# A change to a kernel

A Trainium2 kernel in Tile. Each change is traced through the code before it is run; then its result is given, and at the end why.

## The inputs

From the reference program:

~~~python
D_MODEL = 1024
BATCH = 1
SEQ = 512
DEPTH = 2
CHUNK = 64
Q_BLOCK = 128
HEAD_DIM = 64
A_HEADS = D_MODEL // HEAD_DIM
A_KV_HEADS = 4
IDX_HEADS = 8
IDX_DIM = 64
TOPK_MAX = 256
B_HEADS = D_MODEL // HEAD_DIM
D_FF = 4 * D_MODEL
ROPE_THETA = 10000.0
EPS = 1e-6
N_A = DEPTH // 2
N_B = DEPTH - N_A
A_Q = A_HEADS * HEAD_DIM
A_KV = A_KV_HEADS * HEAD_DIM
A_QI = IDX_HEADS * IDX_DIM
A_IN = A_Q + 2 * A_KV + A_QI + IDX_DIM + IDX_HEADS
A_SPLITS = [A_Q, A_Q + A_KV, A_Q + 2 * A_KV, A_Q + 2 * A_KV + A_QI, A_Q + 2 * A_KV + A_QI + IDX_DIM]
B_QK = B_HEADS * HEAD_DIM
B_KV_IN = 2 * B_QK + B_HEADS
N_MIXERS = 2
N_ATTN_LAYERS = (DEPTH + N_MIXERS - 1) // N_MIXERS
N_GMLP_LAYERS = DEPTH // N_MIXERS
N_HEADS = D_MODEL // HEAD_DIM
N_KV_HEADS = N_HEADS // 4
KV_GROUP = N_HEADS // N_KV_HEADS
Q_WIDTH = N_HEADS * HEAD_DIM
KV_WIDTH = N_KV_HEADS * HEAD_DIM
QKV_WIDTH = Q_WIDTH + 2 * KV_WIDTH
ROPE_PAIRS_AXIS = HEAD_DIM // 4
GRID_W = 64
GMLP_FFN = 6 * D_MODEL
N_MOD = 6
def setup_inputs(seed=0):
    out = dict(first_inputs(seed))
    for name, value in second_inputs(seed + 1).items():
        if name != "x":
            out[name + "_2"] = value
    return out
def setup_inputs(seed=0):
    import zlib
    import numpy as np
    out = dict(_drawn_inputs(seed))
    spreads = {}
    factors = {'g_attn_a': 3.299,
     'g_kv': 8.0,
     'g_attn_b': 8.0,
     'g_mlp': 4.682,
     'g_final': 5.289,
     'norm1_g_2': 2.997,
     'attn_q_norm_g_2': 8.0,
     'attn_k_norm_g_2': 8.0,
     'gmlp_b_in_2': 63.414,
     'gmlp_ln_g_2': 40.637,
     'gmlp_ln_b_2': 200.0,
     'gmlp_b_s_2': 43.427,
     'norm2_g_2': 8.0}
    for name, (base, spread) in spreads.items():
        noise = np.random.default_rng([zlib.crc32(name.encode()), seed]).standard_normal(out[name].shape)
        drawn = base * np.exp(spread * noise) if base else spread * noise
        out[name] = __import__('jax').numpy.asarray(drawn.astype(out[name].dtype))
    for name, factor in factors.items():
        out[name] = (out[name] * factor).astype(out[name].dtype)
    return out
~~~

## The kernel

This version passes the check below. Parts that the changes do not touch are left out, as marked.

~~~python
import heapq
import math
from contextlib import ExitStack, contextmanager
from itertools import zip_longest
import numpy as np
import concourse.bass as bass
import concourse.tile as tile
from concourse import mybir
F32 = mybir.dt.float32
F32R = mybir.dt.float32r
AF = mybir.ActivationFunctionType
ALU = mybir.AluOpType
AX = mybir.AxisListType
PSUM = bass.MemoryType.PSUM
P = 128
S = 512
D = 1024
HALVES = slice(0, S // 2), slice(S // 2, S)
KD = D // P
NB = S // P
DFF = 4 * D
HD = 64
FAR = 1.0e30
FILL = -3.0e38
LARGE = 3.0e38
GONE = -3.4e38
EPS = 1e-6
V_GA, V_GM0, V_GKV, V_GB, V_GM1, V_GF = 0, 8, 16, 24, 32, 40
V_N1, V_N2 = (48, 64), (56, 72)
V_C = 80
V_ADAB = (88, 136)
V_BIN = 184
V_BS = 208
V_QG, V_KG = 224, 226
NV = 228
class View:
    def __init__(self, tile_, steps=(), box=None, flat=True):
        self.tile, self.steps = tile_, steps
        self.box = box if box is not None else (0, tile_.shape[0], 0, tile_.cols)
        self.flat = flat
# ... lines 41 to 60 left out
    def rearrange(self, *a, **k):
        return View(self.tile, self.steps + (("rearrange", a, k),), self.box, False)
    def to_broadcast(self, *a):
        return View(self.tile, self.steps + (("to_broadcast", a, {}),), self.box, False)
    def bitcast(self, *a):
        return View(self.tile, self.steps + (("bitcast", a, {}),), self.box, self.flat)
    def real(self):
        r = self.tile.place()
        for name, a, k in self.steps:
            r = getattr(r, name)(*a, **k)
        return r
    @property
    def size(self):
        return self.box[3] - self.box[2]
class VTile:
    def __init__(self, pool, tag, shape, dt, bufs, name):
        self.pool, self.tag, self.shape, self.dt, self.bufs, self.name = pool, tag, list(shape), dt, bufs, name
        self.cols = math.prod(shape[1:])
        self.writes, self.reads = [], []
        self.left = 0
        self.made = None
        self.index = None
        self.sums = set()
    def place(self):
        if self.made is None:
            p = self.pool
            tag, bufs = (self.tag, self.bufs) if p.shared is None else ("all", p.shared + len(p.slots))
            self.made = p.real().tile(self.shape, self.dt, tag=tag, name=self.name, bufs=bufs)
        return self.made
class VPool:
    def __init__(self, sched, name, bufs, space, before, below):
        self.sched, self.name, self.bufs, self.space = sched, name, bufs, space
        self.before = before
        self.below = below
        self.left = 0
        self.shared = None
        self.open_ = None
        self.slots = {}
    def real(self):
        return self.sched.open_pool(self)
LATENCY = {
# ... lines 102 to 106 left out
class Op:
    __slots__ = ("i", "eng", "name", "args", "kw", "dur", "prio", "preds", "succs", "tiles", "outs", "start", "wait", "pools", "extra", "out")
class Engine:
    def __init__(self, sched, name):
        self.sched, self.name = sched, name
    def __getattr__(self, name):
        return lambda *a, **k: self.sched.record(self.name, name, a, k)
def _overlap(a, b):
    return a[0] < b[1] and b[0] < a[1] and a[2] < b[3] and b[2] < a[3]
def _inside(a, b):
    return b[0] <= a[0] and a[1] <= b[1] and b[2] <= a[2] and a[3] <= b[3]
class Sched:
    def __init__(self, tc):
        self.tc, self.nc = tc, tc.nc
        self.ops, self.pools, self.stack, self.shut = [], [], [], []
        self.bias = 0
        self.gate = None
        self.chain = ExitStack()
        self.live = []
        for e in ("tensor", "vector", "scalar", "gpsimd", "sync"):
            setattr(self, e, Engine(self, e))
    @contextmanager
    def tile_pool(self, name, bufs=1, space=None):
        p = VPool(self, name, bufs, space, list(self.shut), list(self.stack))
        self.pools.append(p)
        self.stack.append(p)
        yield p
        self.stack.pop()
        self.shut.append(p)
    def tile(self, pool, tag, shape, dt, bufs, name):
        bufs = bufs or pool.bufs
        t = VTile(pool, tag, shape, dt, bufs, name)
        q = pool.slots.setdefault(tag, {"free": bufs, "next": 0, "n": 0, "wait": {}, "used": 0})
        t.index, q["n"] = q["n"], q["n"] + 1
        return View(t)
    @contextmanager
    def later(self, n):
        self.bias += n
        yield
        self.bias -= n
    @contextmanager
    def after(self):
        self.gate = len(self.ops) - 1
        yield
        self.gate = None
# ... lines 152 to 188 left out
        o.dur, o.extra = self.cost(o, outs, ins)
# ... lines 190 to 193 left out
        ps = any(x.tile.pool.space is not None for x in ins)
# ... lines 195 to 220 left out
    def order(self):
        ops = self.ops
# ... lines 223 to 232 left out
        def push(t, kind, x):
            nonlocal seq
            seq += 1
            heapq.heappush(ev, (t, seq, kind, x))
        def fits(o):
# ... lines 238 to 241 left out
            for t in o.outs:
# ... lines 243 to 245 left out
                if q["next"] != t.index or not room(t.pool, q):
                    q["wait"].setdefault(t.index, []).append(o)
                    return False
            return True
        def room(p, q):
            if not q["free"]:
                return False
            return p.shared is None or not q["used"] or p.shared > sum(max(0, x["used"] - 1) for x in p.slots.values())
        def wake(p, q):
            for q in [q] if p.shared is None else p.slots.values():
                if room(p, q):
                    for o in q["wait"].pop(q["next"], ()):
                        heapq.heappush(ready[o.eng], (o.prio, o.i, o))
# ... lines 259 to 262 left out
        while ev:
# ... lines 264 to 274 left out
            while again:
                again = False
                for e, heap in ready.items():
                    while heap and busy[e] <= now:
# ... lines 279 to 307 left out
                        for s in o.succs:
                            left[s.i] -= 1
                            s.wait = max(getattr(s, "wait", 0.0), done if e == "sync" else end + LATENCY.get((e, s.eng), 130))
                            if not left[s.i]:
                                push(max(s.wait, now), 0, s)
# ... lines 313 to 325 left out
    def open_pool(self, p):
        if p.open_ is None:
# ... lines 328 to 336 left out
            guard = self.tc.tile_pool(name=p.name, bufs=1, reuse_waits="tile", **kw)
# ... lines 338 to 340 left out
    def emit(self):
        res = self.order()
        real = lambda x: x.real() if isinstance(x, View) else x
        for p in self.pools:
            if not p.before:
                self.open_pool(p)
        with self.tc.manual_schedule():
            for o in res:
                args = [real(x) for x in o.args]
                kw = {k: real(x) for k, x in o.kw.items()}
                getattr(getattr(self.nc, o.eng), o.name)(*args, **kw)
                for p in o.pools:
                    p.left -= 1
        while self.live:
            self.live.pop()[1].__exit__(None, None, None)
class Norm:
    def __init__(self, net, gs, sh, twice=False):
        self.net, self.gs, self.sh, self.twice = net, gs, sh, twice
        self.cols = [None, V_GF] if twice else [None]
        self.acc = self.part = None
        if twice:
            self.r = net.small("rf")
    def add(self, k, c=slice(0, S)):
        net, nc = self.net, self.net.nc
        if self.acc is None:
# ... lines 366 to 370 left out
        for a, col in zip(self.acc, self.cols):
# ... lines 372 to 380 left out
            if k:
                nc.vector.tensor_tensor(a[:, c], a[:, c], sq, ALU.add)
    def split(self, c):
        net, nc = self.net, self.net.nc
        b0 = c.start // P
        ps = net.po()
        n = 2 * P
        for j, a in enumerate(self.acc):
            for i in range(2):
                f = n + 4 * j + 2 * i
                nc.tensor.matmul(ps[:, f : f + 2], a[:, (b0 + i) * P : (b0 + i + 1) * P], net.ones, start=True, stop=True)
        ms, r = net.t(net.np_, "ms", [P, 2]), net.t(net.np_, "r", [P, 2])
        nc.vector.tensor_scalar(ms, ps[:, n : n + 4 : 2], 1.0 / D, EPS, ALU.mult, ALU.add)
        if self.twice:
            m2 = net.t(net.np_, "m2", [P, 2])
            nc.vector.tensor_scalar(m2, ms, EPS, 1.0, ALU.mult, ALU.mult)
            nc.vector.scalar_tensor_tensor(m2, ps[:, n + 4 : n + 8 : 2], 1.0 / D, m2, ALU.mult, ALU.add)
            nc.gpsimd.tensor_tensor(r, m2, net.mhalf[:, :2], ALU.pow)
            with net.sched.later(1000):
                nc.gpsimd.tensor_tensor(self.r[:, b0 : b0 + 2], ms, net.mhalf[:, :2], ALU.pow)
        else:
            nc.gpsimd.tensor_tensor(r, ms, net.mhalf[:, :2], ALU.pow)
        for i in range(2):
            nc.tensor.transpose(ps[:, i * P : (i + 1) * P], r[:, i : i + 1].to_broadcast([P, P]), net.ident)
        for k in range(KD):
            g, s = self.gs[:, k : k + 1], self.sh[:, k : k + 1]
            if k % 2 == 0:
                pair = net.t(net.np_, "y", [P, S])
            y = pair[:, HALVES[k % 2]]
            nc.vector.scalar_tensor_tensor(y, net.h[k][:, c], g, ps[:, :n], ALU.mult, ALU.mult)
            if k % 2 == 0:
                nc.scalar.activation(self.xh[k][:, c], y, AF.Identity, bias=s)
                nc.vector.scalar_tensor_tensor(self.xl[k][:, c], y, s, self.xh[k][:, c].bitcast(F32), ALU.add, ALU.subtract)
            else:
                nc.scalar.activation(y, y, AF.Identity, bias=s)
                net.split(self.xh[k][:, c], self.xl[k][:, c], y, nc.gpsimd)
class Net:
    def __init__(self, ctx, tc, I, out, stop=None):
        self.sched = self.nc = self.tc = Sched(tc)
        self.I, self.out, self.stop = I, out, stop
        self.n = 0
        self.low = None
        pool = lambda name, **kw: ctx.enter_context(self.sched.tile_pool(name, **kw))
        self.pp = pool("pp", space=PSUM)
        self.pp.shared = 4
        self.per = pool("per")
        self.wp = pool("wp", bufs=3)
        self.xp = pool("xp")
        self.np_ = pool("np", bufs=2)
    def name(self, s):
        self.n += 1
        return f"{s}_{self.n}"
    def t(self, pool, tag, shape, dt=F32, bufs=None):
        return self.sched.tile(pool, tag, shape, dt, bufs, self.name(tag))
    def bank(self, tag):
        return self.t(self.pp, tag, [P, S], F32, {"mm": 3, "lg": 3, "tp": 3, "po": 2}[tag])
    def mm(self):
        return self.bank("mm")
    def lg(self):
        return self.bank("lg")
    def tp(self):
        return self.bank("tp")
    def po(self):
        return self.bank("po")
    def split(self, hi, lo, x, eng=None):
        self.nc.scalar.activation(hi, x, AF.Copy)
        eng = eng or self.nc.vector
        eng.tensor_tensor(lo, x, hi.bitcast(F32), ALU.subtract)
    def weight(self, src, n):
        w = self.t(self.wp, "wr", [P, 1024], bufs=2)
        self.nc.sync.dma_start(w[:, :n], src)
        wh = self.t(self.wp, "wh", [P, 1024], F32R)
        wl = self.t(self.wp, "wl", [P, 1024], F32R)
        if self.low is None:
            self.split(wh[:, :n], wl[:, :n], w[:, :n])
        else:
            for f in (0, n // 2):
                c = slice(f, f + n // 2)
                self.split(wh[:, c], wl[:, c], w[:, c], self.low)
        return wh, wl
    def mul3(self, ps, ah, al, bh, bl, first, last):
        mm = self.nc.tensor.matmul
        mm(ps, ah, bh, start=first, stop=False)
        mm(ps, ah, bl, start=False, stop=False)
        mm(ps, al, bh, start=False, stop=last)
    def fm(self, src, xh, xl, w=None):
        kk = len(xh)
        wh, wl = w or self.weight(src.rearrange("p k n -> p (k n)"), kk * P)
        ps = self.mm()
        for k in range(kk):
            c = slice(k * P, (k + 1) * P)
            self.mul3(ps, wh[:, c], wl[:, c], xh[k], xl[k], k == 0, k == kk - 1)
        return ps
    def tm(self, src, xh, xl, evac, banks=("mm", "mm", "lg", "tp")):
        u, _, kk, n = src.shape
        ps = [self.bank(x) for x in banks]
        for j in range(u):
            wh, wl = self.weight(src[j].rearrange("p k n -> p (k n)"), kk * n)
            for b in range(NB):
                tb = slice(b * P, (b + 1) * P)
                for q in range(kk):
                    k = j * kk + q
                    c = slice(q * n, (q + 1) * n)
                    mm = self.nc.tensor.matmul
                    mm(ps[b][:, :n], xh[k][:, tb], wh[:, c], start=k == 0, stop=False)
                    mm(ps[b][:, :n], xh[k][:, tb], wl[:, c], start=False, stop=False)
                    mm(ps[b][:, :n], xl[k][:, tb], wh[:, c], start=False, stop=k == KD - 1)
        for b in range(NB):
            evac(b, ps[b][:, :n])
# ... lines 490 to 498 left out
        ps = self.po()
# ... lines 500 to 502 left out
    def small(self, tag):
        return self.t(self.np_, tag, [P, NB])
    def rms(self):
        nc = self.nc
        ms, r = self.small("ms"), self.small("r")
        nc.vector.tensor_scalar(ms, self.squares(), 1.0 / D, EPS, ALU.mult, ALU.add)
        nc.gpsimd.tensor_tensor(r, ms, self.mhalf[:, :NB], ALU.pow)
        return r, self.spread(r)
    def spread(self, r):
        nc = self.nc
        ps = self.po()
        for b in range(NB):
            nc.tensor.transpose(ps[:, b * P : (b + 1) * P], r[:, b : b + 1].to_broadcast([P, P]), self.ident)
        rb = self.t(self.np_, "y", [P, S])
        nc.scalar.activation(rb, ps, AF.Copy)
        return rb
    def xtiles(self):
        xh = [self.t(self.xp, f"xh{k}", [P, S], F32R) for k in range(KD)]
        xl = [self.t(self.xp, f"xl{k}", [P, S], F32R) for k in range(KD)]
        return xh, xl
    def split_gain(self, col):
        xh, xl = self.xtiles()
        for k in range(KD):
            g = self.vec[:, col + k : col + k + 1]
            self.nc.scalar.activation(xh[k], self.h[k], AF.Copy, scale=g)
            self.nc.vector.scalar_tensor_tensor(xl[k], self.h[k], g, xh[k].bitcast(F32), ALU.mult, ALU.subtract)
        return xh, xl
    def residual(self, k, ps, gate=None, c=slice(0, S)):
        h = self.h[k][:, c]
        if gate is None:
            self.nc.vector.tensor_tensor(h, ps[:, c], h, ALU.add)
        else:
            self.nc.vector.scalar_tensor_tensor(h, ps[:, c], gate[:, k : k + 1], h, ALU.mult, ALU.add)
    def last(self, src, xh, xl, gate, norm):
        kk = len(xh)
        if norm is None:
            for k in range(KD):
                self.residual(k, self.fm(src[k], xh, xl), gate)
            return
        for k in range(KD - 3):
            self.residual(k, self.fm(src[k], xh, xl), gate)
            norm.add(k)
        ks = range(KD - 3, KD)
        ws = [self.weight(src[k].rearrange("p k n -> p (k n)"), kk * P) for k in ks]
        ps = [self.mm() for _ in ks]
        for c in HALVES:
            for k, (wh, wl), p in zip(ks, ws, ps):
                for q in range(kk):
                    w = slice(q * P, (q + 1) * P)
                    self.mul3(p[:, c], wh[:, w], wl[:, w], xh[q][:, c], xl[q][:, c], q == 0, q == kk - 1)
                self.residual(k, p, gate, c)
                norm.add(k, c)
            norm.split(c)
    def first(self, src, xh, xl):
        self.low = self.nc.gpsimd
        ws = [self.weight(s.rearrange("p k n -> p (k n)"), D) for s in src]
        self.low = None
        ps = [self.mm() for _ in src]
        for c in HALVES:
            for t in ((0, 1), (2,)):
                for q in range(KD):
                    w = slice(q * P, (q + 1) * P)
                    for i in t:
                        self.mul3(ps[i][:, c], ws[i][0][:, w], ws[i][1][:, w], xh[q][:, c], xl[q][:, c], q == 0, q == KD - 1)
        return ps
    def mlp(self, xh, xl, w_up, w_down, rb=None, gate=None, side=None, norm=None):
        nc = self.nc
        with self.tc.tile_pool(name=self.name("mlp"), bufs=2) as mp:
            side = None if side is None else side(mp)
            tiles = 0
            def step():
                nonlocal tiles
                tiles += 1
                if side is not None and tiles % 8:
                    next(side, None)
# ... lines 578 to 603 left out
    def rope(self, pool, ps, cos, sin, eng, n=P, q=None, ceng=None):
        nc = self.nc
        if q is None:
            q = self.t(pool, "q", [P, S], bufs=3)
        for a in range(0, P, n):
            nc.scalar.activation(q[a : a + n], ps[0:n], AF.Copy)
        rot = self.t(pool, "rot", [P, S])
        for a in range(0, P, 32):
            b = a ^ 32
            nc.sync.dma_start(rot[a : a + 32], q[b : b + 32])
        (ceng or nc.vector).tensor_tensor(q, q, cos, ALU.mult)
        eng.tensor_tensor(rot, rot, sin, ALU.mult)
        eng.tensor_tensor(q, q, rot, ALU.add)
        return q
    def stacks(self, pool, tag, s, bufs=None):
        nc = self.nc
        a = self.t(pool, tag, [P, S], F32R, bufs)
        b = self.t(pool, tag, [P, S], F32R, bufs)
        nc.scalar.activation(a[0:64], s[0:64], AF.Copy)
        nc.vector.tensor_tensor(a[64:128], s[0:64], a[0:64].bitcast(F32), ALU.subtract)
        nc.scalar.activation(b[64:128], s[64:128], AF.Copy)
        nc.vector.tensor_tensor(b[0:64], s[64:128], b[64:128].bitcast(F32), ALU.subtract)
        return a, b
    def doubles(self, pool, tag, s, scale):
        nc = self.nc
        res = []
        for f in (0, 64):
            src = s[f : f + 64]
            hh = self.t(pool, tag + "h", [P, S], F32R, 4)
            ll = self.t(pool, tag + "l", [P, S], F32R, 4)
            for g in (f, 64 - f):
                nc.scalar.activation(hh[g : g + 64], src, AF.Copy, scale=scale)
            nc.vector.scalar_tensor_tensor(ll[f : f + 64], src, scale, hh[f : f + 64].bitcast(F32), ALU.mult, ALU.subtract)
            nc.scalar.activation(ll[64 - f : 128 - f], ll[f : f + 64].bitcast(F32), AF.Copy)
            res.append((hh, ll))
        return res
    def softmax(self, pool, npr, lhs, rhs, W, masks, extra, rows, sums, h):
        nc = self.nc
        pr = self.t(pool, "pr", [P, sum(W.values())], bufs=npr)
        mn = self.t(pool, "mn", [P, NB], bufs=4)
        f = 0
        for n, (i, L) in enumerate(W.items()):
            ps = self.lg()
            tb = slice(i * P, (i + 1) * P)
            ops = [(a[:, tb], b[:, :L]) for a, b in zip(lhs, rhs)]
            if extra is not None:
                ops.append((extra[0], extra[1][:, :L]))
            for j, (a, b) in enumerate(ops):
                nc.tensor.matmul(ps[:, :L], a, b, start=j == 0, stop=j == len(ops) - 1)
            p = pr[:, f : f + L]
            f += L
            x = slice(i, i + 1)
            nc.vector.tensor_tensor_reduce(p, ps[:, :L], masks[i][:, :L], 1.0 if rows is None else rows[i], LARGE, ALU.add, ALU.min, mn[:, x])
            nc.scalar.activation(p, p, AF.Exp, bias=mn[:, x], scale=-1.0, accum_out=sums[:, 2 * n + h : 2 * n + h + 1])
        return pr
    def inverses(self, pool, sums, n):
        nc = self.nc
        m = 2 * n
        rs = self.t(pool, "rs", [P, m])
        nc.vector.reciprocal(rs, sums)
        wide = self.t(pool, "top", [P, m * HD], bufs=1)
        nc.scalar.activation(wide.rearrange("p (a d) -> p a d", a=m), rs.rearrange("p (a o) -> p a o", o=1).to_broadcast([P, m, HD]), AF.Copy)
        ps = self.po()
        for b in range(n):
            nc.tensor.transpose(ps[:, b * P : (b + 1) * P], wide[:, b * P : (b + 1) * P], self.ident)
        return ps[:, : n * P]
    def turned(self, pool, nth, pr, W, b):
        nc = self.nc
        n = len(W) * P
        tp = self.tp()
        f = g = 0
        c = None
        for i, L in W.items():
            if b * P < L:
                c = g if c is None else c
                nc.tensor.transpose(tp[:, g : g + P], pr[:, f + b * P : f + (b + 1) * P], self.ident)
            f, g = f + L, g + P
        c = slice(c, n)
        th = self.t(pool, "th", [P, n], F32R, nth)
        tl = self.t(pool, "tl", [P, n], F32R, nth)
        self.split(th[:, c], tl[:, c], tp[:, c])
        return th, tl, c
    def heads(self, pool, npr, nth, lhs, rhs, v, o, masks=None, extra=(None, None), causal=True, rows=(None, None), blocks=range(NB), narrow=False):
        nc = self.nc
        n = len(blocks) * P
        W = {i: (i + 1) * P if causal else S for i in blocks}
        keys = range(max(W.values()) // P)
        sums = self.t(pool, "sums", [P, 2 * len(blocks)])
        both = self.t(pool, "o", [P, n], bufs=1)
        for h in range(2):
            pr = self.softmax(pool, npr, lhs[h], rhs[h], W, masks, extra[h], rows[h], sums, h)
            po = self.po()
            for b in keys:
                th, tl, c = self.turned(pool, nth, pr, W, b)
                if narrow:
                    for x, (part, y) in enumerate(((0, th), (0, tl), (64, th))):
                        nc.tensor.matmul(po[0:64, c], v[h][b][:, part : part + 64], y[:, c], start=b == 0 and x == 0, stop=b == keys[-1] and x == 2)
                else:
                    nc.tensor.matmul(po[:, c], v[h][b], th[:, c], start=b == 0, stop=False)
                    nc.tensor.matmul(po[:, c], v[h][b], tl[:, c], start=False, stop=b == keys[-1])
            r = slice(64 * h, 64 * h + 64)
            if narrow:
                nc.scalar.activation(both[r], po[0:64, :n], AF.Copy)
            else:
                top = self.t(pool, "top", [P, n], bufs=1)[0:64]
                nc.scalar.activation(top, po[0:64, :n], AF.Copy)
                nc.vector.tensor_tensor(both[r], po[64:128, :n], top, ALU.add)
        nc.vector.tensor_tensor(both, self.inverses(pool, sums, len(blocks)), both, ALU.mult)
        self.split(o[0][:, :n], o[1][:, :n], both)
    def attn_out(self, o, w, gate=None, norm=None):
        self.last([w[k] for k in range(KD)], [x[0] for x in o], [x[1] for x in o], gate, norm)
    def half_out(self, w, o, c):
        for k in range(KD):
            wh, wl = self.weight(w[k].rearrange("p k n -> p (k n)"), D)
            ps = self.mm()
            for q, (oh, ol) in enumerate(o):
                n = slice(q * P, (q + 1) * P)
                self.mul3(ps[:, c], wh[:, n], wl[:, n], oh[:, : S // 2], ol[:, : S // 2], q == 0, q == KD - 1)
            self.residual(k, ps, None, c)
    def two(self, pool, tag, bufs):
        return [self.t(pool, tag, [P, S], F32R, bufs) for _ in range(2)]
    def layer_a(self, first):
        nc, I, tc = self.nc, self.I, self.tc
        NST = 16
# ... lines 728 to 731 left out
        with ExitStack() as c1:
            pool = c1.enter_context(tc.tile_pool(name="a", bufs=2))
            cos = self.t(pool, "cos", [P, S], bufs=1)
            sin = self.t(pool, "sin", [P, S], bufs=1)
            nc.sync.dma_start(cos, I["rope_a"][0])
            nc.sync.dma_start(sin, I["rope_a"][1])
            nc.vector.tensor_tensor(cos, cos, rb, ALU.mult)
            nc.vector.tensor_tensor(sin, sin, rb, ALU.mult)
# ... lines 740 to 745 left out
            with tc.tile_pool(name="ai", bufs=2) as ip:
                def evac_v(b, ps):
                    x = ps[:, 0:256].rearrange("p (n d) -> p n d", n=4)
                    nc.scalar.activation(v[b][:, :, 0:64], x, AF.Copy, scale=r[:, b : b + 1])
                    nc.vector.scalar_tensor_tensor(v[b][:, :, 64:128], x, r[:, b : b + 1], v[b][:, :, 0:64].bitcast(F32), ALU.mult, ALU.subtract)
# ... lines 751 to 762 left out
                def scores(hh, q):
                    for i in range(1, NB):
                        L = (i + 1) * P
                        ps = self.lg()
                        a = q[:, i * P : (i + 1) * P]
                        nc.tensor.matmul(ps[:, :L], a, kih[:, :L], start=True, stop=False)
                        nc.tensor.matmul(ps[:, :L], a, kil[:, :L], start=False, stop=True)
                        rl = self.t(ip, "rl", [P, S], bufs=3)
                        nc.scalar.activation(rl[:, :L], ps[:, :L], AF.Relu)
# ... lines 772 to 776 left out
                for j in range(4):
                    s = self.rope(pool, self.fm(I["w_qi"][j], xh, xl), cos, sin, nc.vector, q=spare())
                    for hf, q in enumerate(self.stacks(pool, "st", s, NST)):
                        scores(2 * j + hf, q)
                def top(i):
                    nc.gpsimd.memset(sc[i][0:64, i * P + 64 : (i + 1) * P], FILL)
                    for _ in range(16):
                        m8 = self.t(ip, f"m8{i}", [P, 8], bufs=2)
                        nc.vector.max(m8, sc[i])
                        nc.vector.match_replace(sc[i], m8, sc[i], GONE)
                        yield
                    nc.vector.tensor_scalar(sc[i], sc[i], GONE, FAR, ALU.is_gt, ALU.mult)
                kd, qs, o0 = [], [], []
                for _ in top(1):
                    pass
                for j in range(2):
                    s = self.rope(pool, self.fm(I["w_k_a"][j], xh, xl), cos, sin, nc.gpsimd)
                    kd += self.doubles(pool, "kd", s, -0.125)
                self.tm(I["w_v_a"], xh, xl, evac_v)
                def attend(p, j, o, npr, nth, blocks, narrow):
                    self.heads(p, npr, nth, [(q, q) for q in qs[j]], [kd[j // 2]] * 2, [[x[:, j // 2, :] for x in v]] * 2, o, masks, blocks=blocks, narrow=narrow)
                for j in range(KD):
                    s = self.rope(pool, self.fm(I["w_q_a"][j], xh, xl), cos, sin, nc.gpsimd, ceng=nc.gpsimd)
                    qs.append(self.stacks(pool, "st", s, NST))
                    o0.append([self.t(pool, "o", [P, S // 2], F32R, 16) for _ in range(2)])
                    attend(ip, j, o0[j], 3, 3, (0, 1), True)
                for _ in zip_longest(top(2), top(3)):
                    pass
            w = [I["w_o_a"][k] for k in range(KD)]
            with tc.tile_pool(name="aa", bufs=2) as ap:
# ... lines 807 to 809 left out
                for j in range(KD):
                    o1.append(self.two(pool, "st", NST))
                    attend(ap, j, o1[j], 4, 3, (2, 3), False)
                self.low = None
                self.half_out(w, o1, HALVES[1])
    def layer_b(self):
        nc, I, tc = self.nc, self.I, self.tc
        NST = 16
        xh, xl = self.split_gain(V_GKV)
        r, rb = self.rms()
        with ExitStack() as c1:
            pool = c1.enter_context(tc.tile_pool(name="b", bufs=1))
            vf = [self.t(pool, f"v{b}", [P, 16, HD], bufs=1) for b in range(NB)]
            bf = self.t(pool, "bf", [P, 16], bufs=1)
            nc.sync.dma_start(bf, I["b_f"].to_broadcast([P, 16]))
            esel = self.t(pool, "esel", [P, 16], F32R, 1)
            nc.scalar.activation(esel, self.esel, AF.Copy)
            cst = self.t(pool, "cst", [P, S], F32R, 1)
            cm = self.t(pool, "cm", [P, S], bufs=1)
            nc.sync.dma_start(cm, I["causal"])
            masks = [cm[:, S - (i + 1) * P : S] for i in range(NB)]
            z = self.t(pool, "z", [P, NB, 16], bufs=1)
            def evac_f(b, ps):
                nc.vector.scalar_tensor_tensor(z[:, b, :], ps[:, 256:272], r[:, b : b + 1], bf, ALU.mult, ALU.add)
                evac_v(0)(b, ps)
            def evac_v(g):
                def f(b, ps):
                    x = ps[:, 0:256].rearrange("p (n d) -> p n d", n=4)
                    nc.scalar.activation(vf[b][:, 4 * g : 4 * g + 4, :], x, AF.Copy, scale=r[:, b : b + 1])
                return f
            self.tm(I["w_vf_b"], xh, xl, evac_f)
            ks = []
            for j in range(KD):
                ps = self.fm(I["w_k_b"][j], xh, xl)
                s = self.t(pool, "s", [P, S])
                nc.vector.scalar_tensor_tensor(s, ps, -0.125, rb, ALU.mult, ALU.mult)
                ks += list(self.stacks(pool, "ks", s, NST))
            with tc.tile_pool(name="bc", bufs=1) as bp:
                e = self.t(bp, "e", [P, NB, 16])
                nc.vector.scalar_tensor_tensor(e, z, -1.0, z, ALU.mult, ALU.max)
                nc.scalar.activation(e, e, AF.Exp, scale=-1.0)
                nc.scalar.activation(e, e, AF.Ln, bias=1.0)
                nc.vector.scalar_tensor_tensor(e, z, 0.0, e, ALU.min, ALU.subtract)
                lh = self.t(bp, "lh", [P, NB, 16], F32R)
                ll = self.t(bp, "ll", [P, NB, 16], F32R)
                self.split(lh, ll, e)
                traw = self.t(bp, "traw", [P, S + 3 * P])
                nc.sync.dma_start(traw, I["tri"])
                tri = self.t(bp, "tri", [P, S + 3 * P], F32R)
                nc.scalar.activation(tri, traw, AF.Copy)
                ps = self.po()
                for b in range(NB):
                    t = tri[:, (NB - 1 - b) * P : (NB - 1 - b) * P + S]
                    nc.tensor.matmul(ps[0:16, :], lh[:, b, :], t, start=b == 0, stop=False)
                    nc.tensor.matmul(ps[0:16, :], ll[:, b, :], t, start=False, stop=b == NB - 1)
                zero = self.t(bp, "zero", [P, S])
                nc.gpsimd.memset(zero, 0.0)
                nc.scalar.activation(cst, zero, AF.Copy)
                nc.scalar.activation(cst[0:16], ps[0:16], AF.Copy)
                nc.vector.tensor_tensor(cst[32:48], ps[0:16], cst[0:16].bitcast(F32), ALU.subtract)
            for g in range(3):
                self.tm(I["w_v_b"][g], xh, xl, evac_v(g + 1))
            xh, xl = self.split_gain(V_GB)
            with tc.tile_pool(name="ba", bufs=2) as ap:
                o = []
                qs, vs = [], []
                for j in range(KD + 1):
                    if j < KD:
                        with self.sched.later(50 if j else 0):
                            self.low = nc.gpsimd
                            ps = self.fm(I["w_q_b"][j], xh, xl)
                            self.low = None
                            s = self.t(pool, "s", [P, S])
                            nc.vector.tensor_tensor(s, ps, rb, ALU.mult)
                            qs.append([])
                            for hf in range(2):
                                d = self.t(ap, "qd", [P, S])
                                nc.sync.dma_start(d[0:64], s[64 * hf : 64 * hf + 64])
                                nc.sync.dma_start(d[64:128], s[64 * hf : 64 * hf + 64])
                                qh = self.t(ap, "qh", [P, S], F32R, 4)
                                ql = self.t(ap, "ql", [P, S], F32R, 4)
                                self.split(qh, ql, d, nc.gpsimd)
                                qs[j].append((qh, ql))
                            vs.append([])
                            for b in range(NB):
                                x = vf[b][:, 2 * j : 2 * j + 2, :]
                                y = self.t(ap, f"vs{b}", [P, 2, P], F32R, 2)
                                self.split(y[:, :, 0:64], y[:, :, 64:128], x)
                                vs[j].append(y)
                    if j == 0:
                        continue
                    j -= 1
                    o.append(self.two(pool, "ks", NST))
                    sel = [esel[:, h : h + 1].to_broadcast([P, P]) for h in (2 * j, 2 * j + 1)]
                    rhs = [(ks[h], ks[h]) for h in (2 * j, 2 * j + 1)]
                    self.heads(ap, 3, 3, qs[j], rhs, [[y[:, h, :] for y in vs[j]] for h in range(2)], o[j], masks, [(x, cst) for x in sel])
                self.attn_out(o, I["w_o_b"])
    def layer_c(self, x, gate, norm):
        nc, I, tc = self.nc, self.I, self.tc
        xh, xl = x.xh, x.xl
        *kps, q0 = self.first([I["w_k_c"][0], I["w_k_c"][1], I["w_q_c"][0]], xh, xl)
        with self.sched.after(), self.sched.later(2000):
            rb = self.spread(x.r)
            for k in range(KD):
                g = self.vec[:, V_GF + k : V_GF + k + 1]
                nc.vector.scalar_tensor_tensor(self.h[k], self.h[k], g, rb, ALU.mult, ALU.mult)
        with ExitStack() as c1:
            pool = c1.enter_context(tc.tile_pool(name="c", bufs=2))
            tab = {}
            for w, col in (("q", V_QG), ("k", V_KG)):
                for m in range(2):
                    a = self.t(pool, f"tab{w}{m}", [P, S], bufs=1)
                    nc.sync.dma_start(a, I["rope_c"][m])
                    nc.gpsimd.tensor_scalar(a, a, self.vec[:, col + m : col + m + 1], 1.0, ALU.mult, ALU.mult)
                    tab[w, m] = a
            v = [self.t(pool, f"v{b}", [P, 4, P], F32R, 1) for b in range(NB)]
            bd = self.t(pool, "bd", [P, 2], bufs=1)
            zero = self.t(pool, "zero", [P, S], bufs=1)
            nc.gpsimd.memset(zero, 0.0)
            nc.gpsimd.memset(bd, 0.0)
            nc.gpsimd.memset(bd[0:64, 0:1], 1.0)
            nc.gpsimd.memset(bd[64:128, 1:2], 1.0)
            def inverse(ps, st):
                sq = self.t(pool, "sqh", [P, S], bufs=1)
                nc.scalar.activation(sq, ps, AF.Square)
                for b in range(NB):
                    nc.tensor.matmul(st[:, 2 * b : 2 * b + 2], sq[:, b * P : (b + 1) * P], bd, start=True, stop=True)
                ms = self.t(pool, "msh", [P, 8])
                nc.vector.tensor_scalar(ms, st[:, 0:8], 1.0 / HD, EPS, ALU.mult, ALU.add)
                rr = self.t(pool, "rh", [P, 8], bufs=4)
                nc.gpsimd.tensor_tensor(rr, ms, self.mhalf, ALU.pow)
                return rr
            def evac_v(b, ps):
                x = ps.rearrange("p (n d) -> p n d", n=4)
                self.split(v[b][:, :, 0:64], v[b][:, :, 64:128], x)
# ... lines 945 to 975 left out
    def gmlp(self, x, gate, norm):
        nc, I, tc = self.nc, self.I, self.tc
        xh, xl = x.xh, x.xl
        W = 384
        NC = 8
        with ExitStack() as c1:
            pool = c1.enter_context(tc.tile_pool(name="g", bufs=1))
# ... lines 983 to 991 left out
            with tc.tile_pool(name="gv", bufs=2) as vp:
# ... lines 993 to 995 left out
                    def evac(b, ps, c=c, bi=bi):
                        z = self.t(vp, "z", [P, W], bufs=3)
                        nc.vector.tensor_tensor(z, ps, bi, ALU.add)
                        nc.scalar.activation(v[b][:, c, :], z, AF.Gelu)
                        nc.vector.bn_stats(st[b][:, c, :], v[b][:, c, :])
# ... lines 1001 to 1008 left out
            with tc.tile_pool(name="gm", bufs=2) as gp:
# ... lines 1010 to 1064 left out
    def ada(self, i):
        nc, I = self.nc, self.I
        def side(pool):
            m = self.mod[i]
            for q in range(6):
# ... lines 1070 to 1082 left out
                for j in range(0, KD, NB):
                    ps = self.po()
                    for b in range(NB):
                        nc.tensor.transpose(ps[:, b * P : (b + 1) * P], acc[:, (j + b) * P : (j + b + 1) * P], self.ident)
                    o = q * KD + j
                    nc.vector.tensor_reduce(m[:, o : o + NB], ps.rearrange("p (b k) -> p b k", b=NB), AX.X, ALU.add)
# ... lines 1089 to 1093 left out
    def dump(self, name):
        if self.stop == name:
            for k in range(KD):
                self.nc.sync.dma_start(self.out[k], self.h[k])
            return True
        return False
    def build(self):
        nc, I = self.nc, self.I
        self.vec = self.t(self.per, "vec", [P, NV])
        nc.sync.dma_start(self.vec, I["vec"])
        first = self.weight(I["w_ki"].rearrange("p k n -> p (k n)"), D)
        self.h = [self.t(self.per, f"h{k}", [P, S]) for k in range(KD)]
        for k in range(KD):
            nc.sync.dma_start(self.h[k], I["x"][k])
        self.ident = self.t(self.per, "ident", [P, P])
        nc.sync.dma_start(self.ident, I["ident"])
        self.esel = self.t(self.per, "esel", [P, 16])
        nc.sync.dma_start(self.esel, I["esel"])
        self.ones = self.t(self.per, "ones", [P, 2])
        nc.gpsimd.memset(self.ones, 1.0)
        self.mhalf = self.t(self.per, "mhalf", [P, 8])
        nc.gpsimd.memset(self.mhalf, -0.5)
        self.mod = [self.t(self.per, f"mod{i}", [P, 48]) for i in range(2)]
        self.cs = self.t(self.per, "cs", [P, 8])
        c = self.vec[:, V_C : V_C + 8]
        e = self.t(self.per, "ce", [P, 8])
        nc.scalar.activation(e, c, AF.Exp, scale=-1.0)
        nc.vector.tensor_scalar(e, e, 1.0, 1.0, ALU.add, ALU.mult)
        nc.vector.reciprocal(e, e)
        nc.vector.tensor_tensor(self.cs, e, c, ALU.mult)
        self.layers(first)
        self.sched.emit()
    def layers(self, first):
# ... lines 1127 to 1157 left out
        for k in range(KD):
            nc.sync.dma_start(self.out[k], self.h[k])
def _consts():
    f = np.float32
    half = 32
    inv = 1.0 / (10000.0 ** (np.arange(0, HD, 2, dtype=f) / f(HD)))
    ang = np.arange(S, dtype=f)[:, None] * inv[None, :].astype(f)
    sign = np.concatenate([-np.ones(half, f), np.ones(half, f)])
    def table(a):
        c, s = np.cos(a).astype(f).T, np.sin(a).astype(f).T
        c = np.concatenate([c, c])
        s = np.concatenate([s, s]) * sign[:, None]
        return np.stack([np.concatenate([c, c]), np.concatenate([s, s])]).astype(f)
    t = np.arange(S)
    row = (t // 64 - (S // 64) // 2).astype(f)
    col = (t % 64 - 32).astype(f)
    fr = (f(10000.0) ** (-np.arange(16, dtype=f) / f(16))).astype(f)
    ang2 = np.concatenate([row[:, None] * fr, col[:, None] * fr], axis=-1).astype(f)
    causal = np.zeros((P, S), f)
    causal[:, S - P :] = np.where(np.arange(P)[None, :] <= np.arange(P)[:, None], 0.0, FAR)
    tri = np.zeros((P, S + 3 * P), f)
    tri[:, 3 * P :] = (np.arange(P)[:, None] <= np.arange(S)[None, :]).astype(f)
    esel = np.zeros((P, 16), f)
    for h in range(16):
        esel[h, h] = esel[32 + h, h] = 1.0
    return {"rope_a": table(ang), "rope_c": table(ang2), "causal": causal, "tri": tri, "esel": esel, "ident": np.eye(P, dtype=f)}
def _layout(a):
    def fm(w, kk=8):
        k, n = w.shape
        return w.reshape(k // (P * kk), kk, P, n // P, P).transpose(0, 3, 2, 1, 4)
    def tm(w, kk, n):
        k, m = w.shape
        return w.reshape(k // (P * kk), kk, P, m // n, n).transpose(3, 0, 2, 1, 4)
    def col(v):
        return v.reshape(-1, P).T
    cat = np.concatenate
    r = {}
    r["x"] = a["x"][0].T.reshape(KD, P, S)
    w = a["w_in_a"][0]
    r["w_q_a"] = fm(w[:, 0:1024])[0]
    r["w_k_a"] = fm(w[:, 1024:1280])[0]
    r["w_qi"] = fm(w[:, 1536:2048])[0]
    r["w_ki"] = fm(cat([w[:, 2048:2120], np.zeros((D, 56), np.float32)], 1))[0, 0]
    r["w_v_a"] = tm(w[:, 1280:1536], 4, 256)[0]
    r["w_o_a"] = fm(a["w_o_a"][0])[0]
    w = a["w_kv_b"]
    r["w_k_b"] = fm(w[:, 0:1024])[0]
    r["w_vf_b"] = tm(cat([w[:, 1024:1280], w[:, 2048:2064]], 1), 2, 272)[0]
    r["w_v_b"] = tm(w[:, 1280:2048], 4, 256)
    r["b_f"] = a["b_f"].reshape(1, 16)
    r["w_q_b"] = fm(a["w_q_b"][0])[0]
    r["w_o_b"] = fm(a["w_o_b"][0])[0]
    for i in range(2):
        r[f"w_up{i}"] = fm(a["w_up"][i])[0]
        r[f"w_down{i}"] = fm(a["w_down"][i])
        r[f"w_in{i}"] = fm(a["mlp_w_in_2"][i])[0]
        r[f"w_out{i}"] = fm(a["mlp_w_out_2"][i])
    perm = cat([np.arange(0, HD, 2), np.arange(1, HD, 2)])
    swap = cat([perm[32:], perm[:32]])
    w = a["attn_w_qkv_2"][0]
    r["w_q_c"] = fm(w[:, 0:1024].reshape(D, 16, HD)[:, :, perm].reshape(D, 1024))[0]
    r["w_k_c"] = fm(w[:, 1024:1280].reshape(D, 4, HD)[:, :, perm].reshape(D, 256))[0]
    r["w_v_c"] = tm(w[:, 1280:1536], 4, 256)[0]
    r["w_o_c"] = fm(a["attn_w_o_2"][0])[0]
    r["ada_w"] = a["ada_w_2"].reshape(2, KD, P, 6 * D)
    w = a["gmlp_w_in_2"][0]
    r["w_gu"] = fm(w[:, :3072])[0]
    r["w_gv"] = tm(w[:, 3072:], 2, 384)
    r["w_go"] = fm(a["gmlp_w_out_2"][0], 6)
    r["w_s"] = a["gmlp_w_s_2"][0].reshape(8, 2, P, P).transpose(0, 3, 1, 2)
    r["b_in_v"] = a["gmlp_b_in_2"][:, 3072:]
    r["ln_g"] = a["gmlp_ln_g_2"]
    r["ln_b"] = a["gmlp_ln_b_2"]
    vec = [a["g_attn_a"][0], a["g_mlp"][0], a["g_kv"], a["g_attn_b"][0], a["g_mlp"][1], a["g_final"]]
    for i in range(2):
        vec += [a["norm1_g_2"][i], a["norm2_g_2"][i]]
    vec += [a["c_2"][0], a["ada_b_2"][0], a["ada_b_2"][1], a["gmlp_b_in_2"][0, :3072]]
    cols = [col(v) for v in vec] + [a["gmlp_b_s_2"][0].T]
    for g in (a["attn_q_norm_g_2"][0], a["attn_k_norm_g_2"][0]):
        cols += [cat([g[perm], g[perm]])[:, None], cat([g[swap], g[swap]])[:, None]]
    r["vec"] = cat(cols, 1)
    assert r["vec"].shape == (P, NV)
    r.update(_consts())
    return {k: np.ascontiguousarray(v) for k, v in r.items()}
def kernel(**inputs):
    import concourse.bacc as bacc
    from concourse.bass_utils import run_bass_kernel_spmd
    arrays = _layout({k: np.asarray(v) for k, v in inputs.items()})
    nc = bacc.Bacc("TRN2", target_bir_lowering=False, num_devices=1)
    aps = {k: nc.dram_tensor(f"in_{k}", v.shape, mybir.dt.from_np(v.dtype), kind="ExternalInput").ap() for k, v in arrays.items()}
    out = nc.dram_tensor("out_h", (KD, P, S), F32, kind="ExternalOutput").ap()
    with tile.TileContext(nc) as tc, ExitStack() as ctx:
        Net(ctx, tc, aps, out).build()
    r = run_bass_kernel_spmd(nc, [{f"in_{k}": v for k, v in arrays.items()}], core_ids=[0])
    return np.ascontiguousarray(r.results[0]["out_h"].reshape(D, S).T).reshape(1, S, D)
~~~

## The check

Each version is built for the chip and then run in the instruction-level simulator with its race detector on. The run must end, and the outputs must be finite and agree with the reference within bounds. A version can fail by a data race, a semaphore race, a deadlock, NaN or inf, wrong values, a read of memory that it has not written, or a refusal by the build. The simulator fills memory that was never written with NaN and refuses most reads of bytes that still belong to an earlier tile. Tile gives a tile its slot at its first write; tiles of one tag take their slots in the order in which the code first writes them, while other ready work may be reordered; a deadlock over slots is found when the kernel is built.

## Change 1, to the kernel above

~~~diff
--- before.py
+++ after.py
@@ -637,7 +637,7 @@
             nc.scalar.activation(ll[64 - f : 128 - f], ll[f : f + 64].bitcast(F32), AF.Copy)
             res.append((hh, ll))
         return res
-    def softmax(self, pool, npr, lhs, rhs, W, masks, extra, rows, sums, h):
+    def softmax(self, pool, npr, lhs, rhs, W, masks, rows, sums, h, late):
         nc = self.nc
         pr = self.t(pool, "pr", [P, sum(W.values())], bufs=npr)
         mn = self.t(pool, "mn", [P, NB], bufs=4)
@@ -645,16 +645,17 @@
         for n, (i, L) in enumerate(W.items()):
             ps = self.lg()
             tb = slice(i * P, (i + 1) * P)
-            ops = [(a[:, tb], b[:, :L]) for a, b in zip(lhs, rhs)]
-            if extra is not None:
-                ops.append((extra[0], extra[1][:, :L]))
-            for j, (a, b) in enumerate(ops):
-                nc.tensor.matmul(ps[:, :L], a, b, start=j == 0, stop=j == len(ops) - 1)
+            for j, (a, b) in enumerate(zip(lhs, rhs)):
+                nc.tensor.matmul(ps[:, :L], a[:, tb], b[:, :L], start=j == 0, stop=j == len(lhs) - 1)
             p = pr[:, f : f + L]
             f += L
             x = slice(i, i + 1)
             nc.vector.tensor_tensor_reduce(p, ps[:, :L], masks[i][:, :L], 1.0 if rows is None else rows[i], LARGE, ALU.add, ALU.min, mn[:, x])
             nc.scalar.activation(p, p, AF.Exp, bias=mn[:, x], scale=-1.0, accum_out=sums[:, 2 * n + h : 2 * n + h + 1])
+            if not late:
+                rs = self.t(pool, "rs", [P, 1], bufs=4)
+                nc.vector.reciprocal(rs, sums[:, 2 * n + h : 2 * n + h + 1])
+                nc.gpsimd.tensor_scalar(p, p, rs, 1.0, ALU.mult, ALU.mult)
         return pr
     def inverses(self, pool, sums, n):
         nc = self.nc
@@ -683,7 +684,7 @@
         tl = self.t(pool, "tl", [P, n], F32R, nth)
         self.split(th[:, c], tl[:, c], tp[:, c])
         return th, tl, c
-    def heads(self, pool, npr, nth, lhs, rhs, v, o, masks=None, extra=(None, None), causal=True, rows=(None, None), blocks=range(NB), narrow=False):
+    def heads(self, pool, npr, nth, lhs, rhs, v, o, masks=None, causal=True, rows=(None, None), blocks=range(NB), narrow=False, late=False):
         nc = self.nc
         n = len(blocks) * P
         W = {i: (i + 1) * P if causal else S for i in blocks}
@@ -691,7 +692,7 @@
         sums = self.t(pool, "sums", [P, 2 * len(blocks)])
         both = self.t(pool, "o", [P, n], bufs=1)
         for h in range(2):
-            pr = self.softmax(pool, npr, lhs[h], rhs[h], W, masks, extra[h], rows[h], sums, h)
+            pr = self.softmax(pool, npr, lhs[h], rhs[h], W, masks, rows[h], sums, h, late)
             po = self.po()
             for b in keys:
                 th, tl, c = self.turned(pool, nth, pr, W, b)
@@ -708,7 +709,8 @@
                 top = self.t(pool, "top", [P, n], bufs=1)[0:64]
                 nc.scalar.activation(top, po[0:64, :n], AF.Copy)
                 nc.vector.tensor_tensor(both[r], po[64:128, :n], top, ALU.add)
-        nc.vector.tensor_tensor(both, self.inverses(pool, sums, len(blocks)), both, ALU.mult)
+        if late:
+            nc.vector.tensor_tensor(both, self.inverses(pool, sums, len(blocks)), both, ALU.mult)
         self.split(o[0][:, :n], o[1][:, :n], both)
     def attn_out(self, o, w, gate=None, norm=None):
         self.last([w[k] for k in range(KD)], [x[0] for x in o], [x[1] for x in o], gate, norm)
@@ -794,7 +796,7 @@
                     kd += self.doubles(pool, "kd", s, -0.125)
                 self.tm(I["w_v_a"], xh, xl, evac_v)
                 def attend(p, j, o, npr, nth, blocks, narrow):
-                    self.heads(p, npr, nth, [(q, q) for q in qs[j]], [kd[j // 2]] * 2, [[x[:, j // 2, :] for x in v]] * 2, o, masks, blocks=blocks, narrow=narrow)
+                    self.heads(p, npr, nth, [(q, q) for q in qs[j]], [kd[j // 2]] * 2, [[x[:, j // 2, :] for x in v]] * 2, o, masks, blocks=blocks, narrow=narrow, late=True)
                 for j in range(KD):
                     s = self.rope(pool, self.fm(I["w_q_a"][j], xh, xl), cos, sin, nc.gpsimd, ceng=nc.gpsimd)
                     qs.append(self.stacks(pool, "st", s, NST))
@@ -822,9 +824,9 @@
             vf = [self.t(pool, f"v{b}", [P, 16, HD], bufs=1) for b in range(NB)]
             bf = self.t(pool, "bf", [P, 16], bufs=1)
             nc.sync.dma_start(bf, I["b_f"].to_broadcast([P, 16]))
-            esel = self.t(pool, "esel", [P, 16], F32R, 1)
-            nc.scalar.activation(esel, self.esel, AF.Copy)
             cst = self.t(pool, "cst", [P, S], F32R, 1)
+            kc = [self.t(pool, f"kc{h}", [P, S], F32R, 1) for h in range(2)]
+            qc = [self.t(pool, f"qc{h}", [P, S], F32R, 1) for h in range(4)]
             cm = self.t(pool, "cm", [P, S], bufs=1)
             nc.sync.dma_start(cm, I["causal"])
             masks = [cm[:, S - (i + 1) * P : S] for i in range(NB)]
@@ -864,7 +866,10 @@
                     nc.tensor.matmul(ps[0:16, :], ll[:, b, :], t, start=False, stop=b == NB - 1)
                 zero = self.t(bp, "zero", [P, S])
                 nc.gpsimd.memset(zero, 0.0)
-                nc.scalar.activation(cst, zero, AF.Copy)
+                for x in kc:
+                    nc.scalar.activation(x[64:128], zero[64:128], AF.Copy)
+                for x in qc:
+                    nc.scalar.activation(x[64:128], self.esel[64:128, 0:1].to_broadcast([64, S]), AF.Copy)
                 nc.scalar.activation(cst[0:16], ps[0:16], AF.Copy)
                 nc.vector.tensor_tensor(cst[32:48], ps[0:16], cst[0:16].bitcast(F32), ALU.subtract)
             for g in range(3):
@@ -883,12 +888,12 @@
                             nc.vector.tensor_tensor(s, ps, rb, ALU.mult)
                             qs.append([])
                             for hf in range(2):
-                                d = self.t(ap, "qd", [P, S])
-                                nc.sync.dma_start(d[0:64], s[64 * hf : 64 * hf + 64])
-                                nc.sync.dma_start(d[64:128], s[64 * hf : 64 * hf + 64])
+                                x = slice(64 * hf, 64 * hf + 64)
                                 qh = self.t(ap, "qh", [P, S], F32R, 4)
-                                ql = self.t(ap, "ql", [P, S], F32R, 4)
-                                self.split(qh, ql, d, nc.gpsimd)
+                                ql = qc[2 * (j % 2) + hf]
+                                nc.scalar.activation(qh[x], s[x], AF.Copy)
+                                nc.scalar.activation(qh[64 - 64 * hf : 128 - 64 * hf], s[x], AF.Copy)
+                                (nc.vector if hf else nc.gpsimd).tensor_tensor(ql[0:64], s[x], qh[x].bitcast(F32), ALU.subtract)
                                 qs[j].append((qh, ql))
                             vs.append([])
                             for b in range(NB):
@@ -900,9 +905,12 @@
                         continue
                     j -= 1
                     o.append(self.two(pool, "ks", NST))
-                    sel = [esel[:, h : h + 1].to_broadcast([P, P]) for h in (2 * j, 2 * j + 1)]
-                    rhs = [(ks[h], ks[h]) for h in (2 * j, 2 * j + 1)]
-                    self.heads(ap, 3, 3, qs[j], rhs, [[y[:, h, :] for y in vs[j]] for h in range(2)], o[j], masks, [(x, cst) for x in sel])
+                    for hf in range(2):
+                        h = 2 * j + hf
+                        nc.sync.dma_start(kc[hf][0:64].bitcast(F32), ks[h][64 * hf : 64 * hf + 64].bitcast(F32))
+                        nc.sync.dma_start(kc[hf][64:97:32].bitcast(F32), cst[h : h + 33 : 32].bitcast(F32))
+                    rhs = [(ks[2 * j + hf], kc[hf]) for hf in range(2)]
+                    self.heads(ap, 3, 3, qs[j], rhs, [[y[:, h, :] for y in vs[j]] for h in range(2)], o[j], masks)
                 self.attn_out(o, I["w_o_b"])
     def layer_c(self, x, gate, norm):
         nc, I, tc = self.nc, self.I, self.tc
@@ -1107,7 +1115,7 @@
             nc.sync.dma_start(self.h[k], I["x"][k])
         self.ident = self.t(self.per, "ident", [P, P])
         nc.sync.dma_start(self.ident, I["ident"])
-        self.esel = self.t(self.per, "esel", [P, 16])
+        self.esel = self.t(self.per, "esel", [P, 2])
         nc.sync.dma_start(self.esel, I["esel"])
         self.ones = self.t(self.per, "ones", [P, 2])
         nc.gpsimd.memset(self.ones, 1.0)
@@ -1177,9 +1185,8 @@
     causal[:, S - P :] = np.where(np.arange(P)[None, :] <= np.arange(P)[:, None], 0.0, FAR)
     tri = np.zeros((P, S + 3 * P), f)
     tri[:, 3 * P :] = (np.arange(P)[:, None] <= np.arange(S)[None, :]).astype(f)
-    esel = np.zeros((P, 16), f)
-    for h in range(16):
-        esel[h, h] = esel[32 + h, h] = 1.0
+    esel = np.zeros((P, 2), f)
+    esel[64] = esel[96] = 1.0
     return {"rope_a": table(ang), "rope_c": table(ang2), "causal": causal, "tri": tri, "esel": esel, "ident": np.eye(P, dtype=f)}
 def _layout(a):
     def fm(w, kk=8):
~~~

### Trace

1. The diff, hunk by hunk.
 - `softmax`: loses `extra`, gains `late`; matmuls run over `zip(lhs, rhs)`; when not late, a new tag "rs" [P,1] (4 bufs), a reciprocal, and a GpSimd scaling of `p` in place.
 - `heads`: loses `extra`, gains `late=False`; the `inverses` multiply runs only when late.
 - `attend` in layer_a: passes `late=True`.
 - layer_b setup: pool-"b" `esel` goes; `kc` (2) and `qc` (4), F32R [P,512], come.
 - "bc" block: zeroing of `cst` is replaced by writes of `kc[64:128]` and `qc[64:128]`.
 - Query preparation: tags "qd" and "ql" go; `qh` and `qc` are written directly from `s`.
 - Attention loop: two DMAs per head into `kc`; `rhs` becomes `(ks, kc)`.
 - `self.esel` becomes [P,2], with rows 64 and 96 set to 1.

2. Is the score sum still the same? `stacks` gives `ks[2j]` = hi in rows 0–63, lo in 64–127, and `ks[2j+1]` = lo in rows 0–63, hi in 64–127. `qh` holds the rounded query in both halves: for hf=0, x = 0:64 and the other slice is 64:128; for hf=1, x = 64:128 and the other is 0:64. So `qh·ks` gives qh·hi + qh·lo for either parity. `kc[hf][0:64]` copies `ks[h][64*hf : 64*hf+64]`: rows 0–63 for even h, rows 64–127 for odd h, hi both times. `ql[0:64]` times that is ql·hi. Only ql·lo drops out, a product of two rounding remainders. Both `lhs` and `rhs` have length two, so start falls on j=0 and stop on j=1.

3. Does the decay term arrive once per head? `kc[hf][64:97:32]` names rows 64 and 96; `cst[h : h + 33 : 32]` names h and h+32. At h=0 these are 0 and 32; at h=7, 7 and 39; at h=15, 15 and 47. `cst[0:16]` and `cst[32:48]` are the two slices written, the high part and its remainder, so no unwritten row is read even though the zeroing is gone. `qc[64:128]` is `self.esel[64:128, 0:1]` broadcast: 1 at rows 64 and 96, 0 elsewhere. The product is cst hi + lo, as the old selector gave. The other rows of `kc[64:128]` were zeroed. All 128 contraction rows of both operands therefore have a writer.

4. Engines of the query writes. hf=0 runs on GpSimd with `ql[0:64]`, `s[0:64]`, `qh[0:64]`: every operand starts at partition 0, so each core keeps its own partitions. hf=1 runs on VectorE, inputs both at 64 and output at 0. The Trainium skill's VectorE page warns about two SBUF inputs starting in different quadrants; here both start in the same one. The ScalarE shift from `s[0:64]` to `qh[64:128]` has the form `doubles` uses. `self.esel[64:128]` to `qc[64:128]` stays in place.

5. Are the DMAs legal? Both sides are bitcast to F32. The Trainium skill's DMA page says a float32r destination always casts, and casting needs GpSimd issue; with F32 on both sides there is no cast, so sync may issue it. The stride of 32 partitions is in dim 0, the dimension that page says the DGE takes partitions from. Would a builder check object that `kc`, read as F32R, was last written through an F32 view? The bits are F32R values copied from F32R tiles, so the numbers are sound; no printed line shows such a check, and the Trainium skill does not say. This stays a residual doubt.

6. Reuse of `kc` and `qc`. Trip j=0 prepares query 0 in qc[0], qc[1]. Trip 1 prepares query 1 in qc[2], qc[3], then runs heads 0. Trip 2 rewrites qc[0], qc[1] for query 2 before heads 1 is recorded; their readers, heads 0's matmuls, are already recorded, so the write-after-read edge is available. At trip 8 only heads 7 runs, with qc[2], qc[3] from query 7. `kc` is rewritten on every head pair: DMA j+1 follows heads j's matmuls in program order. These are ordinary tiles, so Tile orders RAW, WAR and WAW. Box handling of a stepped row slice in `View.__getitem__` is left out; no guess is made there.

7. Slots. `o[j]` shares tag "ks" with 16 slots, all taken by `ks`. `o[0]` is first written by the split at the end of heads 0, after the last reads of `ks[0]` and `ks[1]`: heads 0's matmuls and the two new `kc` copies. The copies precede those matmuls, so the slots free before they are needed. At j=7, `ks[14]` and `ks[15]` free likewise. Each "rs" is written after its exp and freed by the GpSimd scaling; the fifth reuses the first's slot, whose reader needs nothing from later blocks. Tag "qh" keeps four slots, two per query, with at most two queries alive. No cycle appears.

8. Normalisation. `accum_out` writes `sums[:, 2n+h]`; the reciprocal reads that same column, and the scaling multiplies `p` over exactly its L columns. At n=0, L=128 and f=0; at n=3, L=512 and `p` is columns 768–1279 of `pr`. `f += L` comes after `p` is formed, so the view is right. The row minimum of the negated score makes one exponent exp(0)=1, so the sum is at least 1 and no infinity forms. `turned` reads `pr` after the in-place scaling by RAW order. Both operands of the GpSimd op are in SBUF, and a [P,1] scalar with a 1.0 immediate on that engine matches the passing `tabq0` line. `both` is then already normalised, and skipping the multiply is consistent.

9. Does layer_a keep its scale? `late=True` skips the new block and runs `inverses`. Its "rs" is [P,m] in the layer-a pools, where the late branch never creates the 4-buffer [P,1] tile of that tag. Layer_c's call is left out, so whether it needs `late` or an `extra` keyword is not visible; with the default it would normalise early in the same self-consistent way.

10. Space. Pool "ba" loses qd (2 × 2 KiB) and ql (4 × 2 KiB), 12 KiB; pool "b" gains 6 × 2 KiB, 12 KiB, and loses the small `esel`. In the "bc" phase the new 12 KiB stands beside about 10 KiB of "bc" tiles, while "ba" alone holds 15 KiB of `pr`, 8 KiB of `qh` and 8 KiB of `vs`, so the peak does not move there.

11. Names. `x` is rebound as a slice inside the hf loop and later as `vf[b][...]`, each assigned before use. `I["esel"]` is [P,2], matching the tile. The DMA that fills `self.esel` is issued in `build`, before layer_b reads it.

12. Weighing. No certain fault emerges. The riskiest new access is the strided copy into `kc[hf][64:97:32]` with its F32 bitcast; it is closed by the zeroing of `kc[64:128]`, the writes of `cst[0:16]` and `cst[32:48]`, and dependency tracking on the tile. The leftover risks are a build refusal over the F32-written F32R operand or the stepped partition slice, then the unseen layer_c call. The forecast is a pass.

Verdict before the run: it passes the check (chance of passing: 77 in 100).

### Result

The version passed the check. It also gave the right result on a Trainium2 chip.

## Why change 1 passed

A near version was refused by the build:

~~~text
ValueError: only gpsimd can initiate dmas that cast (dtypes that differ, or float32r to float32r), but attempted to cast in_=AP(tensor=Tile(name='ks_1477_6401', shape=VecI64([128, 512]), dtype=dt.float32r, base_partition=0, manual_sbuf_range=None, manual_base_name=None, donated_from=None), offset=0, ap=[[512, 64], [1, 512]], const_val=None, runtime_checks=(), dep_tracking_offset=None) to out=AP(tensor=Tile(name='kc0_1448_6191', shape=VecI64([128, 512]), dtype=dt.float32r, base_partition=0, manual_sbuf_range=None, manual_base_name=None, donated_from=None), offset=0, ap=[[512, 64], [1, 512]], const_val=None, runtime_checks=(), dep_tracking_offset=None)
[cut]
~~~

From that version to this one:

~~~diff
--- before.py
+++ after.py
@@ -908,6 +908,6 @@
                     for hf in range(2):
                         h = 2 * j + hf
-                        nc.sync.dma_start(kc[hf][0:64], ks[h][64 * hf : 64 * hf + 64])
-                        nc.sync.dma_start(kc[hf][64:97:32], cst[h : h + 33 : 32])
+                        nc.sync.dma_start(kc[hf][0:64].bitcast(F32), ks[h][64 * hf : 64 * hf + 64].bitcast(F32))
+                        nc.sync.dma_start(kc[hf][64:97:32].bitcast(F32), cst[h : h + 33 : 32].bitcast(F32))
                     rhs = [(ks[2 * j + hf], kc[hf]) for hf in range(2)]
                     self.heads(ap, 3, 3, qs[j], rhs, [[y[:, h, :] for y in vs[j]] for h in range(2)], o[j], masks)
~~~

The place most likely to break is the pair of copies into `kc`. `kc`, `ks` and `cst` are all F32R tiles, and `nc.sync` issues the DMAs. The near version wrote `nc.sync.dma_start(kc[hf][0:64], ks[h][64 * hf : 64 * hf + 64])`, and the build refused it: "only gpsimd can initiate dmas that cast (dtypes that differ, or float32r to float32r)". The message names `ks_1477_6401` and `kc0_1448_6191`, so the pair is certain. The second copy, `cst` into `kc[hf][64:97:32]`, has the same types and would likely meet the same refusal; not run alone. Here both sides carry `.bitcast(F32)`, so neither side is float32r and no cast is asked. The rule stands in the message, and the Trainium skill's DMA page agrees: a float32r destination always casts, and only GpSimd issues casts.

The values stay right. The source bits were already written as F32R by `stacks` and by the `cst` writes. `kc[64:128]` is zeroed, and only rows 64 and 96 are then overwritten, from rows h and h+32 of `cst`, both within the written `cst[0:16]` and `cst[32:48]`. `qc` holds 1 in rows 64 and 96 and 0 in the other rows of 64:128, so the decay enters once.

The trace in hindsight. The forecast was right. Step 5 decided it: it found the casting rule, saw F32 on both sides and concluded that "sync may issue it", which the near version's message bears out. Step 3 closed the rows. The result settles step 5's open doubt for this kernel: the builder accepts `kc` read by matmul as F32R after a write through an F32 view. It also settles step 6's open point about the stepped row slice and step 9's about the unseen layer_c call, neither of which broke the run. Steps 6 and 9 rested on left-out lines, and said so.

To carry over. When a change adds a sync-issued DMA between F32R tiles, check that both sides are bitcast to F32, and that every row the later matmul reads has been written with F32R values, zeros or ones.
